# Transformer layer with compressed and windowed attention, gated branch, merged output projection

A Trainium2 kernel in raw Bass, and a series of changes to it. Each change is traced through the code, then its result is given.

The sync engine streams the weights, apart from the gate columns, as granules of 256 rows by 512 columns into the `RING = 4` slots of `raw`; the scalar engine copies each into `w_hi`, the vector engine subtracts to form `w_lo`, and the tensor engine adds three products per row block and token tile into the PSUM tensor `acc`. The counters `raw_landed`, `hi_ready`, `lo_ready` and `granule_used` order these four streams, with splits running `AHEAD = 3` granules early. The attention of one head is spread over the 16 slices of a weight half by `attend`, which uses the single-bank PSUM tensors `ps_s`, `ps_t` and `ps_o` and counts finished results in `o_added`. In the last projection the scalar engine sums squares, the Pool engine applies `g_post` to all but the last 512 columns, and the vector engine scales by `y_rstd` and adds the residual. The sync engine stores the pieces as `out_ready` rises.

## The inputs

The reference program's inputs, by name, type and shape:

~~~text
x: float32 [1, 256, 4096]
rel_bias: float32 [32, 16]
pre_norm: float32 [1, 4096]
w_in: float32 [1, 4096, 21552]
cmp_pe_k: float32 [1, 32, 128]
cmp_w1_k: float32 [1, 4096, 128]
cmp_w2_k: float32 [1, 128, 128]
cmp_pe_v: float32 [1, 32, 128]
cmp_w1_v: float32 [1, 4096, 128]
cmp_w2_v: float32 [1, 128, 128]
w_out_a: float32 [1, 2048, 4096]
sgu_norm: float32 [1, 2048]
sgu_w: float32 [1, 16, 128, 128]
sgu_b: float32 [1, 16, 128]
w_out_b: float32 [1, 2048, 4096]
w_out: float32 [1, 4096, 4096]
post_norm: float32 [1, 4096]
~~~

## The kernel

This version passes the check below. Parts that the changes do not touch are left out, as marked.

~~~python
from contextlib import ExitStack
import numpy as np
import concourse.bass as bass
from concourse import mybir
F32 = mybir.dt.float32
F32R = mybir.dt.float32r
ALU = mybir.AluOpType
ACT = mybir.ActivationFunctionType
AX = mybir.AxisListType
ds = bass.ds
P = 128
T = 256
NT = T // P
D = 4096
KD = D // P
HEADS, GROUPS, DH = 16, 4, 128
AW = HEADS * DH
KV = GROUPS * DH
BW = 2048
BG = 16
NGATE = 3 * HEADS
L_CMP, STRIDE = 32, 16
NC = (T - L_CMP) // STRIDE + 1
BUCKETS, MAX_DIST = 32, 128
WINDOW, L_SEL, N_SEL = 512, 64, 16
EPS = 1e-6
MASKED = -1e30
SCALE = float(DH) ** -0.5
S_LATE = (slice(0, T), slice(NC, NC + T))
S_EARLY = (slice(T, T + P), slice(2 * NC + T, 2 * NC + T + P))
S_CMP = (slice(NC + T, 2 * NC + T), slice(0, NC))
CMP_SHIFT = P // STRIDE
CMP_SEEN = (P - L_CMP) // STRIDE + 1
assert CMP_SHIFT + CMP_SEEN == NC
assert T <= WINDOW and T // L_SEL <= N_SEL
C_Q, C_KV, C_GATE = 0, AW, AW + 6 * KV
C_ZA = C_GATE + NGATE
C_U, C_V, C_ZB = C_ZA + AW, C_ZA + AW + BW, C_ZA + AW + 2 * BW
C_MA = C_ZA + AW + 3 * BW
IN_WIDTH = C_MA + 2 * D
NB = 512
KG = 2
GE = KG * NB
RING = 4
AHEAD = 3
SL = KD // KG
YSL = AW // P // KG
LANE = 32
GATE_KT = 8
GATE_SL = KD // GATE_KT
H_CMP, H_KV, H_Q, H_U, H_V, H_ZB, H_ZA, H_M, H_Y, H_W = 0, 2, 6, 10, 14, 18, 22, 26, 42, 58
G_GATE = SL * H_U
WARM = 22
MIX_SLOT = 4
def granule_of(half):
    if half <= H_Q + 3:
        return SL * half
    if half <= H_Y:
        return SL * half + GATE_SL
    if half <= H_W:
        return granule_of(H_Y) + YSL * (half - H_Y)
    return granule_of(H_W) + SL * (half - H_W)
G_END = granule_of(H_W) + SL * (D // NB)
def buckets():
    n = np.arange(T, dtype=np.int32)
    exact = BUCKETS // 2
    nf = np.maximum(n, 1).astype(np.float32)
    large = exact + (np.log(nf / np.float32(exact)) / np.float32(np.log(MAX_DIST / exact))
                     * np.float32(BUCKETS - exact)).astype(np.int32)
    return np.where(n < exact, n, np.minimum(large, BUCKETS - 1))
def selectors():
    b = buckets()
    falling = np.zeros((BUCKETS + 1, 2 * T), np.float32)
    rising = np.zeros((BUCKETS + 1, 2 * T), np.float32)
    for i in range(2 * T):
        dist = T - 1 - i
        falling[b[dist] if dist >= 0 else BUCKETS, i] = 1.0
        dist = i - T
        rising[b[dist] if dist >= 0 else BUCKETS, i] = 1.0
    return np.concatenate([falling, rising], axis=1)
def wait(eng, sem, value):
    if isinstance(value, int) and value <= 0:
        return
    eng.wait_ge(sem, value)
def layer_kernel(nc, x_nat, x_t, rel_bias, pre_norm_t, w_in, pe_t, w1_k, w2_k, w1_v, w2_v, w_out_a,
                 sgu_norm, sgu_w_t, sgu_b_t, w_out_b, w_out, post_norm, select, any_valid, out):
    m_dram = nc.dram_tensor("merge_gates", (2 * D // NB, P, NT, NB), F32, kind="Internal").ap()
    fall_dram = nc.dram_tensor("bias_falling", (HEADS, 2 * T), F32, kind="Internal")
    bias_dram = nc.dram_tensor("bias_tiles", (HEADS, P, T), F32, kind="Internal").ap()
    with ExitStack() as ctx:
        def sb(name, shape, dt=F32, stack=ctx):
            return stack.enter_context(nc.sbuf_tensor(name, shape, dt))
        def sem(name):
            return ctx.enter_context(nc.semaphore(name))
# ... lines 95 to 164 left out
        acc = ctx.enter_context(nc.psum_tensor("acc", [P, 2, NT, 512], F32))
        ps_s = ctx.enter_context(nc.psum_tensor("ps_s", [P, 512], F32))
        ps_t = ctx.enter_context(nc.psum_tensor("ps_t", [P, 512], F32))
        ps_o = ctx.enter_context(nc.psum_tensor("ps_o", [P, 512], F32))
        ps_x = ctx.enter_context(nc.psum_tensor("ps_x", [P, 512], F32))
        raw_landed = [sem(f"raw_landed{s}") for s in range(RING)]
        hi_ready, lo_ready = sem("hi_ready"), sem("lo_ready")
        first_landed, first_hi, first_lo = sem("first_landed"), sem("first_hi"), sem("first_lo")
        granule_used = sem("granule_used")
        evac_act, evac_dve = sem("evac_act"), sem("evac_dve")
        xt_landed = [sem(f"xt_landed{s}") for s in range(SL)]
        g_landed, ident_made, eps_made = sem("g_landed"), sem("ident_made"), sem("eps_made")
        h_hi, h_lo = sem("h_hi"), sem("h_lo")
        xn_landed = [sem(f"xn_landed{s}") for s in range(4)]
# ... lines 179 to 210 left out
        def gate_parts(slot):
            return w_hi[:, slot, 0:GATE_KT * 2 * NGATE].rearrange("p (k b n) -> p k b n", k=GATE_KT, b=2)
        def gate_raw(slot):
            return raw[:, slot, 0:GATE_KT * NGATE].rearrange("p (k n) -> p k n", k=GATE_KT)
        def is_gate(g):
            return isinstance(g, int) and G_GATE <= g < G_GATE + GATE_SL
        pieces = [(j, c, n) for c, n in ((0, 512), (512, 1024), (1536, 1024), (2560, 1024), (3584, 512))
                  for j in range(NT)]
        assert sum(n for _, _, n in pieces) == NT * D
        block = ctx.enter_context(nc.Block())
        @block.sync
        def _(sp):
            def load(g, slot, w, row, col, kt=KG, width=NB):
                pitch = w.shape[1]
                offset = col + row * pitch
                if not isinstance(offset, int):
                    offset = sp.snap(offset)
                wait(sp, lo_ready, g - RING + 1)
                src = bass.AP(w.tensor, offset, [[pitch, P], [P * pitch, kt], [1, width]])
                sp.dma_start(raw[:, slot, 0:kt * width].rearrange("p (a n) -> p a n", a=kt), src
                             ).then_inc(raw_landed[slot], 16)
            def half(g, w, col, n=SL):
                for s in range(n):
                    load(g + s, s % RING, w, s * KG * P, col)
            sp.dma_start(g_pre, pre_norm_t).then_inc(g_landed, 16)
            for s in range(SL):
                sp.dma_start(xt_raw[s].rearrange("p (a t) -> p a t", a=KG),
                             x_t[s * KG * P:(s + 1) * KG * P, :].rearrange("(a p) t -> p a t", p=P)
                             ).then_inc(xt_landed[s], 16)
                if s == 0:
                    for k, sem_ in enumerate((first_landed, raw_landed[0])):
                        sp.dma_start(raw[:, 0, k * NB:(k + 1) * NB], w_in[k * P:(k + 1) * P, C_KV:C_KV + NB]
                                     ).then_inc(sem_, 16)
                else:
                    load(s, s % RING, w_in, s * KG * P, C_KV)
            half(SL, w_in, C_KV + KV)
            with sp.Fori(0, 2) as i:
                for par in range(2):
                    half(granule_of(H_KV + par) + 2 * SL * i, w_in, (C_KV + 2 * KV + par * KV) + 2 * KV * i)
            with sp.Fori(0, 2) as i:
                for par in range(2):
                    half(granule_of(H_Q + par) + 2 * SL * i, w_in, (C_Q + par * NB) + 2 * NB * i)
            for s in range(GATE_SL):
                load(G_GATE + s, s % RING, w_in, s * GATE_KT * P, C_GATE, GATE_KT, NGATE)
            for h0, col in ((H_U, C_U), (H_V, C_V), (H_ZB, C_ZB), (H_ZA, C_ZA)):
                with sp.Fori(0, 2) as i:
                    for par in range(2):
                        half(granule_of(h0 + par) + 2 * SL * i, w_in, (col + par * NB) + 2 * NB * i)
            with sp.Fori(0, D // NB) as i:
                for par in range(2):
                    half(granule_of(H_M + par) + 2 * SL * i, w_in, (C_MA + par * NB) + 2 * NB * i)
            with sp.Fori(0, D // NB) as i:
                for par, w in enumerate((w_out_a, w_out_b)):
                    half(granule_of(H_Y + par) + 2 * YSL * i, w, i * NB, YSL)
            with sp.Fori(0, D // NB // 2) as i:
                for par in range(2):
                    half(granule_of(H_W + par) + 2 * SL * i, w_out, par * NB + 2 * NB * i)
            out_t = out[0].rearrange("(a p) n -> p a n", p=P)
            for k, (j, c, n) in enumerate(pieces):
                sp.wait_ge(out_ready, k + 1)
                sp.dma_start(out_t[:, j, c:c + n], y[:, j, c:c + n]).then_inc(out_stored, 16)
            sp.wait_ge(out_stored, 16 * len(pieces))
        @block.gpsimd
        def _(pool):
            pool.memset(ident[:], 0.0).then_inc(ident_made, 1)
            pool.wait_ge(ident_made, 1)
            pool.affine_select(out=ident[:], in_=ident[:], compare_op=ALU.not_equal, fill=1.0, base=0,
# ... lines 278 to 292 left out
            pool.dma_start(bias_dram, bass.AP(fall_dram, P - 1, [[2 * T, HEADS], [-1, P], [1, T]])
                           ).then_inc(bias_stored, 16)
            pool.wait_ge(h_lo, KD)
            for i, (w1_d, w2_d) in enumerate(((w1_k, w2_k), (w1_v, w2_v))):
                for c in range(4):
# ... lines 298 to 361 left out
            def load_gates(c, k):
                pool.dma_start(m_in[:, k], m_dram[ds(k * (D // NB) + c, 1)].rearrange("c p a n -> p (c a) n")
                               ).then_inc(m_loaded[k], 16)
# ... lines 365 to 373 left out
            pool.wait_ge(merge_steps, 5 * (D // NB))
            def load_residual(cols):
                pool.dma_start(g_post[:, cols], post_norm[cols].partition_broadcast(P)).then_inc(gpost_landed, 16)
                pool.dma_start(x_res[:, :, cols], x_nat[:, cols].rearrange("(a p) n -> p a n", p=P)
                               ).then_inc(res_landed, 16)
            with pool.Fori(0, D // NB - 1) as c:
                cols = ds(c * NB, NB)
                load_residual(cols)
                pool.wait_ge(gpost_landed, 16 * c + 16)
                pool.wait_ge(y_squared, 2 * c + 2)
                for j in range(NT):
                    pool.tensor_tensor(y[:, j, cols], y[:, j, cols], g_post[:, cols],
                                       ALU.mult).then_inc(y_weighted, 1)
            load_residual(slice(D - NB, D))
        @block.scalar
        def _(act):
            def split(g, slot):
                act.wait_ge(raw_landed[slot], 16 + 4 * (g - slot))
                wait(act, granule_used, g - RING + 1)
                if is_gate(g):
                    act.activation(gate_parts(slot)[:, :, 0, :], gate_raw(slot), ACT.Copy).then_inc(hi_ready, 1)
                    return
                act.activation(w_hi[:, slot, :], raw[:, slot, :], ACT.Copy).then_inc(hi_ready, 1)
            def split_h(s):
                act.wait_ge(xt_landed[s], 16)
                for a in range(KG):
                    kt = KG * s + a
                    act.activation(a_hi[:, kt, :], xt_raw[s][:, a * T:(a + 1) * T], ACT.Copy,
                                   scale=g_pre[:, kt:kt + 1]).then_inc(h_hi, 1)
            def half_end(g_end):
                act.wait_ge(granule_used, g_end)
            def to_sbuf(dest, pair, func=ACT.Copy, sem_=None, scale=None):
                for j in range(NT):
                    ins = act.activation(dest(j), acc[:, pair, j, :], func, scale=rstd[:, j:j + 1])
                    if j == NT - 1:
                        ins.then_inc(evac_act, 1)
                    elif sem_ is not None:
                        ins.then_inc(sem_, 1)
                return ins
            def attend(k, h, par):
# ... lines 414 to 424 left out
                        rows, width = (P, 3 * P) if b < 2 else (LANE + NC, P)
                        act.activation(probs_t[0:rows, 0:width], ps_t[0:rows, 0:width], ACT.Copy
                                       ).then_inc(probs_copied, 1)
            act.wait_ge(eps_made, 1)
            act.activation(root[:, 0:1], eps[:], ACT.Copy)
            act.wait_ge(g_landed, 16)
            split_h(0)
            act.wait_ge(first_landed, 16)
            act.activation(w_hi[:, 0, 0:NB], raw[:, 0, 0:NB], ACT.Copy).then_inc(first_hi, 1)
            act.wait_ge(raw_landed[0], 16)
            act.activation(w_hi[:, 0, NB:GE], raw[:, 0, NB:GE], ACT.Copy).then_inc(hi_ready, 1)
            for s in range(1, AHEAD):
                split_h(s)
                split(s, s)
            for par in range(2):
                for k in range(SL):
                    if par == 0 and k + AHEAD < SL:
                        split_h(k + AHEAD)
                    split(SL * par + k + AHEAD, (k + AHEAD) % RING)
                if par == 0:
                    act.wait_ge(x_mean, 1)
                    act.wait_ge(eps_made, 1)
                    act.activation(root[:], mean[:], ACT.Sqrt, bias=eps[:, 0:1], scale=1.0 / D).then_inc(x_root, 1)
                    act.wait_ge(x_rstd, 1)
                half_end(SL * (par + 1))
# ... lines 450 to 475 left out
            act.wait_ge(granule_used, G_GATE + GATE_SL)
            act.activation(gates_t, ps_x[0:2 * NGATE, 0:T], ACT.Copy).then_inc(gates_t_copied, 1)
            act.wait_ge(gate_turned, 1)
            for j in range(NT):
                act.activation(gates[:, j, :], ps_x[:, T + j * NGATE:T + (j + 1) * NGATE], ACT.Sigmoid,
                               scale=rstd[:, j:j + 1]).then_inc(gate_act, 1)
            def head_half(sec, par, i, dest, func):
                g0 = granule_of(H_U + 4 * sec + par) + 2 * SL * i
# ... lines 484 to 522 left out
            def turn_hi(q):
                act.wait_ge(o_turned, q + 1)
                dest = (b_hi if q < 16 else o_hi)[:, q % 16, :]
                act.activation(dest, (ps_s if q % 2 == 0 else ps_t)[:, 0:T], ACT.Copy).then_inc(o_hi_done, 1)
            merge_gate_half(0, turn_hi)
            with act.Fori(1, D // NB) as i:
                merge_gate_half(i, None)
            def merged_hi(c, q):
                act.wait_ge(m_turned, 4 * c + q + 1)
                act.activation(a_hi[:, ds(4 * c + q, 1), :].rearrange("p a t -> p (a t)"),
                               (ps_s if q % 2 == 0 else ps_t)[:, 0:T], ACT.Copy).then_inc(m_hi_done, 1)
            def y_half(c, first_):
                g0 = granule_of(H_Y) + 2 * YSL * c
                for k in range(2 * YSL):
                    split(g0 + k + AHEAD, (k + AHEAD) % RING)
                    if not first_ and 2 <= k < 6:
                        merged_hi(c - 1, k - 2)
            y_half(0, True)
            with act.Fori(1, D // NB) as c:
                y_half(c, False)
            def w_half(c, par, last_merged=False):
                g0 = granule_of(H_W) + SL * c
                for k in range(SL):
                    split(g0 + k + AHEAD, (k + AHEAD) % RING)
                    if last_merged and 2 <= k < 6:
                        merged_hi(D // NB - 1, k - 2)
                half_end(g0 + SL)
                if last_merged:
                    act.wait_ge(merge_steps, 5 * (D // NB))
                for j in range(NT):
                    act.activation(y[:, j, ds(c * NB, NB)], acc[:, par, j, :], ACT.Copy)
                    wait(act, y_squared, 2 * c + (j - 1))
                    act.activation(junk[:, j, :], acc[:, par, j, :], ACT.Square,
                                   accum_out=y_ss[:, j, ds(c, 1)]).then_inc(y_squared, 1)
            w_half(0, 0, last_merged=True)
            w_half(1, 1)
            with act.Fori(1, D // NB // 2 - 1) as i:
                for par in range(2):
                    w_half(2 * i + par, par)
            w_half(D // NB - 2, 0)
            last = D // NB - 1
            for k in range(SL - AHEAD):
                split(granule_of(H_W) + SL * last + k + AHEAD, (k + AHEAD) % RING)
            act.activation(root[:, 0:1], eps[:], ACT.Sqrt)
            for j in range(NT):
                act.wait_ge(last_tile, j + 1)
                act.wait_ge(y_squared, 2 * last + j - 1)
                act.activation(junk[:, j, :], acc[:, 1, j, :], ACT.Square,
                               accum_out=y_ss[:, j, last:last + 1]).then_inc(y_squared, 1)
            act.wait_ge(y_mean, 1)
            act.activation(root[:], mean[:], ACT.Sqrt, bias=eps[:, 0:1], scale=1.0 / D).then_inc(y_root, 1)
        @block.vector
        def _(dve):
            def split(g, slot):
                dve.wait_ge(hi_ready, g + 1)
                if is_gate(g):
                    hi, lo = (gate_parts(slot)[:, :, b, :] for b in range(2))
                    dve.tensor_tensor(lo, gate_raw(slot), hi.bitcast(F32), ALU.subtract).then_inc(lo_ready, 1)
                    return
                dve.tensor_tensor(w_lo[:, slot, :], raw[:, slot, :], w_hi[:, slot, :].bitcast(F32), ALU.subtract
                                  ).then_inc(lo_ready, 1)
            def split_h(s):
                for a in range(KG):
                    kt = KG * s + a
                    dve.wait_ge(h_hi, kt + 1)
                    dve.scalar_tensor_tensor(out=a_lo[:, kt, :], in0=xt_raw[s][:, a * T:(a + 1) * T],
                                             scalar=g_pre[:, kt:kt + 1], in1=a_hi[:, kt, :].bitcast(F32),
                                             op0=ALU.mult, op1=ALU.subtract).then_inc(h_lo, 1)
            def square_x(k):
                dve.wait_ge(xn_landed[k % 4], 16 * (k // 4 + 1))
                dve.tensor_tensor_reduce(x_sq[k % 4], x_sq[k % 4], x_sq[k % 4], 1.0, 0.0, ALU.mult, ALU.add,
                                         x_ss[:, k % 2, k // 2:k // 2 + 1]).then_inc(x_squared, 1)
            def turned_to(dest, m):
                dve.wait_ge(turned, m + 1)
                for a, ps in enumerate((ps_t, ps_o)):
                    dve.tensor_copy(dest[:, 2 * a:2 * a + 2, :], ps[:].rearrange("p (g t) -> p g t", g=2)
                                    ).then_inc(turned_copied, 1)
            def attend(k, h, par, sec, i):
                for b, slot in enumerate((1, 5, 9)):
                    n = 3 * h + b
                    if k == slot:
# ... lines 604 to 618 left out
                        else:
                            for j in range(NT):
                                dve.scalar_tensor_tensor(
                                    out=scores[:, LANE * j:LANE * j + NC], in0=ps_s[:, S_CMP[j]], scalar=SCALE,
                                    in1=cmp_bias[:, j, :, ds(h, 1)].rearrange("p n a -> p (n a)"),
                                    op0=ALU.mult, op1=ALU.add).then_inc(biased, 1)
                            both = scores[:, 0:NT * LANE].rearrange("p (j n) -> p j n", j=NT)[:, :, 0:NC]
                            dve.wait_ge(biased, 2 * n + 2)
                            dve.tensor_reduce(neg_max[:], both, AX.X, ALU.max, negate=True).then_inc(maxed, 2)
                    if k == slot + 5:
                        dve.wait_ge(probs_ready, 2 * n + 2)
                        dve.reciprocal(recip[:], sums[:, b, :]).then_inc(coef_steps, 1)
                        dve.wait_ge(coef_steps, 2 * n + 1)
                        dve.tensor_tensor(coef[:], recip[:],
# ... lines 633 to 636 left out
                        for j in range(NT):
                            pv = (ps_t if b == 2 and j == 1 else ps_o)[:, j * DH:(j + 1) * DH]
                            o_h = q_o[:, ds(h, 1), j * DH:(j + 1) * DH].rearrange("p a d -> p (a d)")
                            if b == 0:
                                dve.tensor_scalar(o_h, pv, coef[:, j:j + 1], None, ALU.mult
                                                  ).then_inc(o_added, 1)
                            else:
                                dve.wait_ge(o_added, 2 * n)
                                dve.scalar_tensor_tensor(out=o_h, in0=pv, scalar=coef[:, j:j + 1], in1=o_h, op0=ALU.mult,
                                                         op1=ALU.add).then_inc(o_added, 1)
            def mix(m):
                dve.wait_ge(gated, m + 1)
                for q in range(4):
                    grp, j = 2 * m + q // 2, q % 2
                    cols = slice(grp * P, (grp + 1) * P)
                    dve.scalar_tensor_tensor(out=u_b[:, j, cols], in0=ps_x[:, q * P:(q + 1) * P],
                                             scalar=sgu_bias[:, grp:grp + 1], in1=u_b[:, j, cols],
                                             op0=ALU.add, op1=ALU.mult).then_inc(mixed, 1)
            dve.memset(eps[:], EPS).then_inc(eps_made, 1)
            dve.memset(rel[BUCKETS:BUCKETS + 1, :], MASKED).then_inc(rel_masked, 1)
            split_h(0)
            for cols, hi_there, lo_there in ((slice(0, NB), first_hi, first_lo), (slice(NB, GE), hi_ready, lo_ready)):
                dve.wait_ge(hi_there, 1)
                dve.tensor_tensor(w_lo[:, 0, cols], raw[:, 0, cols], w_hi[:, 0, cols].bitcast(F32), ALU.subtract
                                  ).then_inc(lo_there, 1)
            for s in range(1, AHEAD):
                split_h(s)
                split(s, s)
            for par in range(2):
                for k in range(SL):
                    if par == 0 and k + AHEAD < SL:
                        split_h(k + AHEAD)
# ... lines 669 to 672 left out
                        dve.wait_ge(cmpb_done, 1)
                        dve.tensor_copy(cmp_bias[:, 1].rearrange("p n h -> p (n h)"), ps_x[:, 0:NC * HEADS]
                                        ).then_inc(cmpb_copied, 1)
                        dve.tensor_copy(cmp_bias[:, 0, 0:CMP_SEEN].rearrange("p n h -> p (n h)"),
                                        ps_x[:, CMP_SHIFT * HEADS:NC * HEADS]).then_inc(cmpb_copied, 1)
                        dve.memset(cmp_bias[:, 0, CMP_SEEN:NC], MASKED).then_inc(cmpb_copied, 1)
                    if par == 0 and k >= 8:
                        square_x(k - 8)
                    if par == 1 and k == 6:
                        turned_to(cmp_t[:, 0], 0)
                if par == 0:
                    dve.wait_ge(x_squared, 8)
                    dve.tensor_reduce(mean[:], x_ss[:], AX.X, ALU.add).then_inc(x_mean, 1)
                    dve.wait_ge(x_root, 1)
                    dve.reciprocal(rstd[:], root[:]).then_inc(x_rstd, 1)
            def add_embedding(kv, half_):
                dve.wait_ge(turned_copied, 4)
                dve.wait_ge(cmpw_landed[kv], 96)
                kvt = cmp_t[:, kv].rearrange("p g (j r) -> p (g j) r", r=STRIDE)
                dest = late[kv].rearrange("p (j r) -> p j r", r=STRIDE) if half_ else kvt
                emb = pe[kv][:, half_ * STRIDE:(half_ + 1) * STRIDE].rearrange("p (a r) -> p a r", a=1)
                dve.tensor_tensor(dest, kvt, emb.broadcast_to([P, GROUPS * T // STRIDE, STRIDE]), ALU.add
                                  ).then_inc(pe_added, 1)
# ... lines 696 to 730 left out
            own = gates[:, 0, :].rearrange("p (h b) -> p h b", b=3)[:, :, 0]
            dve.tensor_scalar(own, own, valid[:, 0:1], None, ALU.mult).then_inc(gate_valid, 1)
            dve.wait_ge(gate_valid, 1)
            with dve.Fori(0, 2) as i:
# ... lines 735 to 777 left out
            def turn_lo(q):
                dve.wait_ge(o_hi_done, q + 1)
                hi, lo = (b_hi, b_lo) if q < 16 else (o_hi, o_lo)
                dve.tensor_tensor(lo[:, q % 16, :], (ps_s if q % 2 == 0 else ps_t)[:, 0:T],
                                  hi[:, q % 16, :].bitcast(F32), ALU.subtract).then_inc(o_lo_done, 1)
            for par in range(2):
                g0 = granule_of(H_M + par)
# ... lines 785 to 794 left out
            def merged_lo(c, q):
                dve.wait_ge(m_hi_done, 4 * c + q + 1)
                kt = ds(4 * c + q, 1)
                dve.tensor_tensor(a_lo[:, kt, :].rearrange("p a t -> p (a t)"), (ps_s if q % 2 == 0 else ps_t)[:, 0:T],
                                  a_hi[:, kt, :].rearrange("p a t -> p (a t)").bitcast(F32), ALU.subtract
                                  ).then_inc(m_lo_done, 1)
            def y_half(c, first_):
# ... lines 802 to 819 left out
                dve.wait_ge(merge_steps, 5 * c + 4)
                dve.tensor_tensor(merged, merged, part_a, ALU.add).then_inc(merge_steps, 1)
            y_half(0, True)
            with dve.Fori(1, D // NB) as c:
# ... lines 824 to 830 left out
                for k in range(SL):
                    split(g0 + SL * c + k + AHEAD, (k + AHEAD) % RING)
            last = D // NB - 1
            for k in range(SL - AHEAD):
                split(g0 + SL * last + k + AHEAD, (k + AHEAD) % RING)
            dve.wait_ge(gpost_landed, 16 * (D // NB))
            def weight_last(j):
                dve.wait_ge(y_squared, 2 * last + j + 1)
                dve.tensor_tensor(y[:, j, last * NB:], acc[:, 1, j, :], g_post[:, last * NB:], ALU.mult
                                  ).then_inc(last_weighted, 1)
            weight_last(0)
            dve.wait_ge(y_squared, 2 * (D // NB))
            dve.tensor_reduce(mean[:], y_ss[:], AX.X, ALU.add).then_inc(y_mean, 1)
            dve.wait_ge(y_root, 1)
            dve.reciprocal(y_rstd[:], root[:]).then_inc(y_rs, 1)
            dve.wait_ge(y_rs, 1)
            dve.wait_ge(res_landed, 16 * (D // NB))
            for k, (j, c, n) in enumerate(pieces):
                if k == 3:
                    weight_last(1)
                dve.wait_ge(y_weighted, 2 * min((c + n) // NB, last))
                if c + n > last * NB:
                    dve.wait_ge(last_weighted, 2)
                dve.scalar_tensor_tensor(out=y[:, j, c:c + n], in0=y[:, j, c:c + n], scalar=y_rstd[:, j:j + 1],
                                         in1=x_res[:, j, c:c + n], op0=ALU.mult, op1=ALU.add
                                         ).then_inc(out_ready, 1)
        @block.tensor
        def _(pe_):
            def granule(g, slot, pair, s, n, hi, lo):
                pe_.wait_ge(lo_ready, g + 1)
                for a in range(KG):
                    kt = KG * s + a
                    wh, wl = (w[:, slot, a * NB:(a + 1) * NB] for w in (w_hi, w_lo))
                    for j in range(NT):
                        tok = slice(j * P, (j + 1) * P)
                        dst = acc[:, pair, j, :]
                        pe_.matmul(dst, hi[:, kt, tok], wh, start=(kt == 0), stop=False)
                        pe_.matmul(dst, hi[:, kt, tok], wl, start=False, stop=False)
                        last = pe_.matmul(dst, lo[:, kt, tok], wh, start=False, stop=(kt == KG * n - 1))
                last.then_inc(granule_used, 1)
            assert KG == 2
            def first_granule():
                pe_.wait_ge(h_hi, KG)
                for a in range(KG):
                    pe_.wait_ge((first_hi, hi_ready)[a], 1)
                    for j in range(NT):
                        pe_.matmul(acc[:, 0, j, :], a_hi[:, a, j * P:(j + 1) * P], w_hi[:, 0, a * NB:(a + 1) * NB],
                                   start=(a == 0), stop=False)
                pe_.wait_ge(h_lo, KG)
                for a in range(KG):
                    pe_.wait_ge((first_lo, lo_ready)[a], 1)
                    wh, wl = (w[:, 0, a * NB:(a + 1) * NB] for w in (w_hi, w_lo))
                    for j in range(NT):
                        tok = slice(j * P, (j + 1) * P)
                        pe_.matmul(acc[:, 0, j, :], a_hi[:, a, tok], wl, start=False, stop=False)
                        last = pe_.matmul(acc[:, 0, j, :], a_lo[:, a, tok], wh, start=False, stop=False)
                last.then_inc(granule_used, 1)
            def last_granule():
                pe_.wait_ge(lo_ready, G_END)
                for j in range(NT):
                    for a in range(KG):
                        kt = KD - KG + a
                        wh, wl = (w[:, RING - 1, a * NB:(a + 1) * NB] for w in (w_hi, w_lo))
                        tok = slice(j * P, (j + 1) * P)
                        pe_.matmul(acc[:, 1, j, :], a_hi[:, kt, tok], wh, start=False, stop=False)
                        pe_.matmul(acc[:, 1, j, :], a_hi[:, kt, tok], wl, start=False, stop=False)
                        last = pe_.matmul(acc[:, 1, j, :], a_lo[:, kt, tok], wh, start=False, stop=(a == KG - 1))
                    last.then_inc(last_tile, 1)
            def transposes(par):
                for grp in range(GROUPS):
                    for j in range(NT):
                        ps = (ps_t, ps_o)[grp // 2]
                        col = (grp % 2) * T + j * P
                        last = pe_.transpose(ps[:, col:col + P], stage[:, par, j, grp * P:(grp + 1) * P], ident[:])
                last.then_inc(turned, 1)
            def attend(k, h, sec, par):
                for b, slot in enumerate((0, 4, 8)):
# ... lines 908 to 922 left out
                    if k == slot + 3:
                        pe_.wait_ge(probs_ready, 2 * n + 2)
                        if first_:
                            pe_.wait_ge(turned_copied, 16)
                        else:
                            pe_.wait_ge(probs_copied, n)
                        if b < 2:
                            for c in range(3):
                                last = pe_.transpose(ps_t[:, c * P:(c + 1) * P], scores[:, c * P:(c + 1) * P],
                                                     ident[:])
                        else:
                            last = pe_.transpose(ps_t[:, 0:P], scores[:, 0:P], ident[:])
                        last.then_inc(probs_turned, 1)
                    if k == slot + 5:
                        pe_.wait_ge(probs_copied, n + 1)
                        if not first_:
                            pe_.wait_ge(o_added, 2 * n)
                        if b < 2:
                            v = v_n[:, b, :, sec * DH:(sec + 1) * DH]
                            pe_.matmul(ps_o[:, 0:DH], probs_t[:, T:T + P], v[:, 0, :], start=True, stop=True)
                            pe_.matmul(ps_o[:, DH:2 * DH], probs_t[:, 0:P], v[:, 0, :], start=True, stop=False)
                            last = pe_.matmul(ps_o[:, DH:2 * DH], probs_t[:, P:T], v[:, 1, :], start=False,
                                              stop=True)
                        else:
                            for j in range(NT):
                                rows = slice(LANE * j, LANE * j + NC)
                                last = pe_.matmul((ps_o, ps_t)[j][:, j * DH:(j + 1) * DH], probs_t[rows, 0:P],
                                                  vc[rows, sec * DH:(sec + 1) * DH], start=True, stop=True)
                        last.then_inc(pv_done, 1)
                if k == SL - 1:
                    pe_.wait_ge(o_added, 6 * h + 6)
            pe_.wait_ge(ident_made, 2)
            for _warm in range(WARM):
                pe_.transpose(ps_t[:, 0:P], ident[:], ident[:])
            first_granule()
            for par in range(2):
                for s in range(SL):
                    if par == 0 and s == 0:
                        continue
                    if par == 0:
                        pe_.wait_ge(h_lo, KG * (s + 1))
                    granule(SL * par + s, s % RING, par, s, SL, a_hi, a_lo)
                    if par == 0 and s == 1:
# ... lines 966 to 968 left out
                                   ).then_inc(fall_done, 1)
                        for n in range(NC):
                            off = 2 * T + T + P - STRIDE * n - (L_CMP - 1)
                            last = pe_.matmul(ps_x[:, n * HEADS:(n + 1) * HEADS], pick[:, off:off + P], rel,
                                              start=True, stop=True)
                        last.then_inc(cmpb_done, 1)
                    if par == 1 and s == 5:
                        pe_.wait_ge(evac_act, 1)
                        transposes(0)
            for i in range(2):
                for par in range(2):
                    pe_.wait_ge(evac_act, (H_KV + par - 1) + 2 * i)
                    for s in range(SL):
# ... lines 982 to 1001 left out
            def compress_k():
                pe_.wait_ge(turned_copied, 8)
                pe_.wait_ge(hid_act, 1)
                pe_.matmul(ps_t[:, 0:GROUPS * NC], w2[0], hid[0], start=True, stop=True).then_inc(cmp_done, 1)
            def compress_v():
                pe_.wait_ge(hid_act, 2)
                for j in range(NT):
                    for grp in range(GROUPS):
                        last = pe_.matmul(ps_o[LANE * j:LANE * j + NC, grp * DH:(grp + 1) * DH],
                                          hid[1][:, grp * NC:(grp + 1) * NC], w2[1], start=True, stop=True)
                last.then_inc(cmp_done, 1)
# ... lines 1013 to 1033 left out
            for s in range(GATE_SL):
                pe_.wait_ge(lo_ready, G_GATE + s + 1)
                for a in range(GATE_KT):
                    kt = GATE_KT * s + a
# ... lines 1038 to 1102 left out
            def turn_merged(c, q):
                pe_.wait_ge(merge_steps, 5 * c + 5)
                if q >= 2:
                    pe_.wait_ge(m_lo_done, 4 * c + q - 1)
                ps = ps_s if q % 2 == 0 else ps_t
                for j in range(NT):
                    last = pe_.transpose(ps[:, j * P:(j + 1) * P], merged[:, j, q * P:(q + 1) * P], ident[:])
                last.then_inc(m_turned, 1)
            def y_half(c, first_):
                for k, (hi, lo) in enumerate(((o_hi, o_lo), (b_hi, b_lo))):
                    if first_:
                        pe_.wait_ge(m_act, 4 * (D // NB) - 2 + 2 * k)
                    else:
                        pe_.wait_ge(merge_steps, 5 * c - 3 + 2 * k)
                    for s in range(YSL):
                        granule((granule_of(H_Y) + YSL * k + s) + 2 * YSL * c, s % RING, k, s, YSL, hi, lo)
                        if not first_ and k == 0 and 1 <= s < 5:
                            turn_merged(c - 1, s - 1)
            pe_.wait_ge(o_lo_done, 2 * AW // P)
            y_half(0, True)
            with pe_.Fori(1, D // NB) as c:
                y_half(c, False)
            def w_half(c, par, first_=False, n=SL):
                if first_:
                    pe_.wait_ge(merge_steps, 5 * (D // NB) - 3)
                for s in range(n):
                    if first_ and s == SL - 2:
                        pe_.wait_ge(m_lo_done, KD)
                    if first_ and s == 0:
                        pe_.wait_ge(m_lo_done, KD - 4)
                    granule((granule_of(H_W) + s) + SL * c, s % RING, par, s, SL, a_hi, a_lo)
                    if first_ and 1 <= s < 5:
                        turn_merged(D // NB - 1, s - 1)
# ... lines 1136 to 1138 left out
            with pe_.Fori(1, D // NB // 2 - 1) as i:
                for par in range(2):
                    pe_.wait_ge(y_squared, 4 * i - 2 + 2 * par)
                    w_half(2 * i + par, par)
            for c in (D // NB - 2, D // NB - 1):
                pe_.wait_ge(y_squared, 2 * c - 2)
                w_half(c, c % 2, n=SL if c % 2 == 0 else SL - 1)
            last_granule()
GATE = (1, 2, 0)
_OUT = ((1, T, D), "float32")
def kernel(**inputs):
    import concourse.bacc as bacc
    from concourse.bass_utils import run_bass_kernel_spmd
    a = {k: np.asarray(v) for k, v in inputs.items()}
    arrays = {
        "x_nat": a["x"][0],
        "x_t": np.ascontiguousarray(a["x"][0].T),
        "rel_bias": a["rel_bias"],
        "pre_norm_t": np.ascontiguousarray(a["pre_norm"][0].reshape(KD, P).T),
        "w_in": a["w_in"][0],
        "pe_t": np.ascontiguousarray(np.stack([a["cmp_pe_k"][0].T, a["cmp_pe_v"][0].T])),
        "w1_k": a["cmp_w1_k"][0], "w2_k": a["cmp_w2_k"][0],
        "w1_v": a["cmp_w1_v"][0], "w2_v": a["cmp_w2_v"][0],
        "w_out_a": a["w_out_a"][0],
        "sgu_norm": a["sgu_norm"][0],
        "sgu_w_t": np.ascontiguousarray(a["sgu_w"][0].transpose(2, 0, 1)),
        "sgu_b_t": np.ascontiguousarray(a["sgu_b"][0].T),
        "w_out_b": a["w_out_b"][0],
        "w_out": a["w_out"][0],
        "post_norm": a["post_norm"][0],
        "select": selectors(),
        "any_valid": (np.arange(P) >= L_CMP - 1).astype(np.float32).reshape(P, 1),
    }
    nc = bacc.Bacc("TRN2", target_bir_lowering=False, num_devices=1)
    args = [nc.dram_tensor(f"in_{n}", v.shape, mybir.dt.from_np(v.dtype), kind="ExternalInput").ap()
            for n, v in arrays.items()]
    args.append(nc.dram_tensor("out_dram", _OUT[0], F32, kind="ExternalOutput").ap())
    layer_kernel(nc, *args)
    feeds = {f"in_{n}": np.ascontiguousarray(v) for n, v in arrays.items()}
    return run_bass_kernel_spmd(nc, [feeds], core_ids=[0]).results[0]["out_dram"]
~~~

## The check

Each version is built for the chip and then run in the instruction-level simulator with its race detector on. The run must end, and the outputs must be finite and agree with the reference within bounds. A version can fail by a data race (a PSUM bank conflict among them), a semaphore race, a deadlock, NaN or inf, wrong values, a read of memory that it has not written, or a refusal by the build. The simulator fills memory that was never written with NaN and refuses most reads of bytes that still belong to an earlier tile.

## Change 1, to the kernel above

~~~diff
--- before.py
+++ after.py
@@ -214,8 +214,8 @@
             return raw[:, slot, 0:GATE_KT * NGATE].rearrange("p (k n) -> p k n", k=GATE_KT)
         def is_gate(g):
             return isinstance(g, int) and G_GATE <= g < G_GATE + GATE_SL
-        pieces = [(j, c, n) for c, n in ((0, 512), (512, 1024), (1536, 1024), (2560, 1024), (3584, 512))
-                  for j in range(NT)]
+        pieces = [(j, c, n) for j in range(NT)
+                  for c, n in ((0, 512), (512, 1024), (1536, 1024), (2560, 1024), (3584, 512))]
         assert sum(n for _, _, n in pieces) == NT * D
         block = ctx.enter_context(nc.Block())
         @block.sync
@@ -563,14 +563,15 @@
             last = D // NB - 1
             for k in range(SL - AHEAD):
                 split(granule_of(H_W) + SL * last + k + AHEAD, (k + AHEAD) % RING)
-            act.activation(root[:, 0:1], eps[:], ACT.Sqrt)
+            act.activation(y_rstd[:, 0:1], eps[:], ACT.Sqrt)
             for j in range(NT):
                 act.wait_ge(last_tile, j + 1)
                 act.wait_ge(y_squared, 2 * last + j - 1)
                 act.activation(junk[:, j, :], acc[:, 1, j, :], ACT.Square,
                                accum_out=y_ss[:, j, last:last + 1]).then_inc(y_squared, 1)
-            act.wait_ge(y_mean, 1)
-            act.activation(root[:], mean[:], ACT.Sqrt, bias=eps[:, 0:1], scale=1.0 / D).then_inc(y_root, 1)
+                act.wait_ge(y_mean, j + 1)
+                act.activation(root[:, j:j + 1], mean[:, j:j + 1], ACT.Sqrt, bias=eps[:, 0:1], scale=1.0 / D
+                               ).then_inc(y_root, 1)
         @block.vector
         def _(dve):
             def split(g, slot):
@@ -834,23 +835,19 @@
             for k in range(SL - AHEAD):
                 split(g0 + SL * last + k + AHEAD, (k + AHEAD) % RING)
             dve.wait_ge(gpost_landed, 16 * (D // NB))
-            def weight_last(j):
-                dve.wait_ge(y_squared, 2 * last + j + 1)
-                dve.tensor_tensor(y[:, j, last * NB:], acc[:, 1, j, :], g_post[:, last * NB:], ALU.mult
-                                  ).then_inc(last_weighted, 1)
-            weight_last(0)
-            dve.wait_ge(y_squared, 2 * (D // NB))
-            dve.tensor_reduce(mean[:], y_ss[:], AX.X, ALU.add).then_inc(y_mean, 1)
-            dve.wait_ge(y_root, 1)
-            dve.reciprocal(y_rstd[:], root[:]).then_inc(y_rs, 1)
-            dve.wait_ge(y_rs, 1)
             dve.wait_ge(res_landed, 16 * (D // NB))
-            for k, (j, c, n) in enumerate(pieces):
-                if k == 3:
-                    weight_last(1)
+            for j, c, n in pieces:
+                if c == 0:
+                    dve.wait_ge(y_squared, 2 * last + j + 1)
+                    dve.tensor_reduce(mean[:, j:j + 1], y_ss[:, j, :], AX.X, ALU.add).then_inc(y_mean, 1)
+                    dve.wait_ge(y_root, j + 1)
+                    dve.reciprocal(y_rstd[:, j:j + 1], root[:, j:j + 1]).then_inc(y_rs, 1)
+                    dve.wait_ge(y_rs, j + 1)
                 dve.wait_ge(y_weighted, 2 * min((c + n) // NB, last))
                 if c + n > last * NB:
-                    dve.wait_ge(last_weighted, 2)
+                    dve.tensor_tensor(y[:, j, last * NB:], acc[:, 1, j, :], g_post[:, last * NB:], ALU.mult
+                                      ).then_inc(last_weighted, 1)
+                    dve.wait_ge(last_weighted, j + 1)
                 dve.scalar_tensor_tensor(out=y[:, j, c:c + n], in0=y[:, j, c:c + n], scalar=y_rstd[:, j:j + 1],
                                          in1=x_res[:, j, c:c + n], op0=ALU.mult, op1=ALU.add
                                          ).then_inc(out_ready, 1)
@@ -885,16 +882,19 @@
                         pe_.matmul(acc[:, 0, j, :], a_hi[:, a, tok], wl, start=False, stop=False)
                         last = pe_.matmul(acc[:, 0, j, :], a_lo[:, a, tok], wh, start=False, stop=False)
                 last.then_inc(granule_used, 1)
-            def last_granule():
-                pe_.wait_ge(lo_ready, G_END)
+            def last_granules():
                 for j in range(NT):
-                    for a in range(KG):
-                        kt = KD - KG + a
-                        wh, wl = (w[:, RING - 1, a * NB:(a + 1) * NB] for w in (w_hi, w_lo))
-                        tok = slice(j * P, (j + 1) * P)
-                        pe_.matmul(acc[:, 1, j, :], a_hi[:, kt, tok], wh, start=False, stop=False)
-                        pe_.matmul(acc[:, 1, j, :], a_hi[:, kt, tok], wl, start=False, stop=False)
-                        last = pe_.matmul(acc[:, 1, j, :], a_lo[:, kt, tok], wh, start=False, stop=(a == KG - 1))
+                    for s in range(SL - RING, SL):
+                        if j == 0:
+                            pe_.wait_ge(lo_ready, G_END - SL + s + 1)
+                        for a in range(KG):
+                            kt = KG * s + a
+                            wh, wl = (w[:, s % RING, a * NB:(a + 1) * NB] for w in (w_hi, w_lo))
+                            tok = slice(j * P, (j + 1) * P)
+                            pe_.matmul(acc[:, 1, j, :], a_hi[:, kt, tok], wh, start=False, stop=False)
+                            pe_.matmul(acc[:, 1, j, :], a_hi[:, kt, tok], wl, start=False, stop=False)
+                            last = pe_.matmul(acc[:, 1, j, :], a_lo[:, kt, tok], wh, start=False,
+                                              stop=(kt == KD - 1))
                     last.then_inc(last_tile, 1)
             def transposes(par):
                 for grp in range(GROUPS):
@@ -1142,8 +1142,8 @@
                     w_half(2 * i + par, par)
             for c in (D // NB - 2, D // NB - 1):
                 pe_.wait_ge(y_squared, 2 * c - 2)
-                w_half(c, c % 2, n=SL if c % 2 == 0 else SL - 1)
-            last_granule()
+                w_half(c, c % 2, n=SL if c % 2 == 0 else SL - RING)
+            last_granules()
 GATE = (1, 2, 0)
 _OUT = ((1, T, D), "float32")
 def kernel(**inputs):
~~~

The change finishes the output one token tile at a time, computing `mean`, `root` and `y_rstd` per `j`, and moves the last `RING` granules into `last_granules`, run tile by tile. Two things are to be checked: whether every wait on `granule_used` and `lo_ready` can be met without increments from those granules, and whether the early `Sqrt` write to `y_rstd[:, 0:1]` is ordered against its other accesses.

With `n=SL - RING`, the last half runs `granule` for s = 0 to 11, so `granule_used` ends at G_END - 16 + 12 = G_END - 4. The largest request for it comes from the scalar engine's `split` of granule G_END - 1, which waits for `g - RING + 1` = G_END - 4. `last_granules` asks `lo_ready` for G_END - 3 up to G_END, one per vector split, and each split waits on `hi_ready`. Slots 0 to 3 therefore fill with no increment from `last_granules`.

The early `Sqrt` into `y_rstd[:, 0:1]` stands before tile 0's `ACT.Square` in the scalar engine's strict FIFO queue. That square raises `y_squared` to 15, the vector reduce answers with `y_mean` 1, the `Sqrt` of `root[:, 0:1]` with `y_root` 1, and then `dve.reciprocal` writes `y_rstd[:, 0:1]`. Its reader follows `dve.wait_ge(y_rs, j + 1)`.

Tile 1 repeats the chain with `y_squared` 16 and counts of 2, on column 1. Each wait is answered by a step that precedes it, and the two writes of column 0 are ordered.

Verdict: it passes the check.

Result: the version passed the check.

## Change 2, to the kernel above

~~~diff
--- before.py
+++ after.py
@@ -50,7 +50,7 @@
 GATE_SL = KD // GATE_KT
 H_CMP, H_KV, H_Q, H_U, H_V, H_ZB, H_ZA, H_M, H_Y, H_W = 0, 2, 6, 10, 14, 18, 22, 26, 42, 58
 G_GATE = SL * H_U
-WARM = 22
+WARM = 10
 MIX_SLOT = 4
 def granule_of(half):
     if half <= H_Q + 3:
@@ -214,8 +214,8 @@
             return raw[:, slot, 0:GATE_KT * NGATE].rearrange("p (k n) -> p k n", k=GATE_KT)
         def is_gate(g):
             return isinstance(g, int) and G_GATE <= g < G_GATE + GATE_SL
-        pieces = [(j, c, n) for c, n in ((0, 512), (512, 1024), (1536, 1024), (2560, 1024), (3584, 512))
-                  for j in range(NT)]
+        pieces = [(j, c, n) for j in range(NT)
+                  for c, n in ((0, 512), (512, 1024), (1536, 1024), (2560, 1024), (3584, 512))]
         assert sum(n for _, _, n in pieces) == NT * D
         block = ctx.enter_context(nc.Block())
         @block.sync
@@ -237,12 +237,7 @@
                 sp.dma_start(xt_raw[s].rearrange("p (a t) -> p a t", a=KG),
                              x_t[s * KG * P:(s + 1) * KG * P, :].rearrange("(a p) t -> p a t", p=P)
                              ).then_inc(xt_landed[s], 16)
-                if s == 0:
-                    for k, sem_ in enumerate((first_landed, raw_landed[0])):
-                        sp.dma_start(raw[:, 0, k * NB:(k + 1) * NB], w_in[k * P:(k + 1) * P, C_KV:C_KV + NB]
-                                     ).then_inc(sem_, 16)
-                else:
-                    load(s, s % RING, w_in, s * KG * P, C_KV)
+                load(s, s % RING, w_in, s * KG * P, C_KV)
             half(SL, w_in, C_KV + KV)
             with sp.Fori(0, 2) as i:
                 for par in range(2):
@@ -428,12 +423,7 @@
             act.wait_ge(eps_made, 1)
             act.activation(root[:, 0:1], eps[:], ACT.Copy)
             act.wait_ge(g_landed, 16)
-            split_h(0)
-            act.wait_ge(first_landed, 16)
-            act.activation(w_hi[:, 0, 0:NB], raw[:, 0, 0:NB], ACT.Copy).then_inc(first_hi, 1)
-            act.wait_ge(raw_landed[0], 16)
-            act.activation(w_hi[:, 0, NB:GE], raw[:, 0, NB:GE], ACT.Copy).then_inc(hi_ready, 1)
-            for s in range(1, AHEAD):
+            for s in range(AHEAD):
                 split_h(s)
                 split(s, s)
             for par in range(2):
@@ -654,12 +644,7 @@
                                              op0=ALU.add, op1=ALU.mult).then_inc(mixed, 1)
             dve.memset(eps[:], EPS).then_inc(eps_made, 1)
             dve.memset(rel[BUCKETS:BUCKETS + 1, :], MASKED).then_inc(rel_masked, 1)
-            split_h(0)
-            for cols, hi_there, lo_there in ((slice(0, NB), first_hi, first_lo), (slice(NB, GE), hi_ready, lo_ready)):
-                dve.wait_ge(hi_there, 1)
-                dve.tensor_tensor(w_lo[:, 0, cols], raw[:, 0, cols], w_hi[:, 0, cols].bitcast(F32), ALU.subtract
-                                  ).then_inc(lo_there, 1)
-            for s in range(1, AHEAD):
+            for s in range(AHEAD):
                 split_h(s)
                 split(s, s)
             for par in range(2):
@@ -676,9 +661,10 @@
                         dve.tensor_copy(cmp_bias[:, 0, 0:CMP_SEEN].rearrange("p n h -> p (n h)"),
                                         ps_x[:, CMP_SHIFT * HEADS:NC * HEADS]).then_inc(cmpb_copied, 1)
                         dve.memset(cmp_bias[:, 0, CMP_SEEN:NC], MASKED).then_inc(cmpb_copied, 1)
-                    if par == 0 and k >= 8:
-                        square_x(k - 8)
-                    if par == 1 and k == 6:
+                    if par == 0 and k >= 12:
+                        square_x(2 * (k - 12))
+                        square_x(2 * (k - 12) + 1)
+                    if par == 1 and k == 4:
                         turned_to(cmp_t[:, 0], 0)
                 if par == 0:
                     dve.wait_ge(x_squared, 8)
@@ -841,13 +827,12 @@
             weight_last(0)
             dve.wait_ge(y_squared, 2 * (D // NB))
             dve.tensor_reduce(mean[:], y_ss[:], AX.X, ALU.add).then_inc(y_mean, 1)
+            weight_last(1)
             dve.wait_ge(y_root, 1)
             dve.reciprocal(y_rstd[:], root[:]).then_inc(y_rs, 1)
             dve.wait_ge(y_rs, 1)
             dve.wait_ge(res_landed, 16 * (D // NB))
-            for k, (j, c, n) in enumerate(pieces):
-                if k == 3:
-                    weight_last(1)
+            for j, c, n in pieces:
                 dve.wait_ge(y_weighted, 2 * min((c + n) // NB, last))
                 if c + n > last * NB:
                     dve.wait_ge(last_weighted, 2)
@@ -868,17 +853,16 @@
                         pe_.matmul(dst, hi[:, kt, tok], wl, start=False, stop=False)
                         last = pe_.matmul(dst, lo[:, kt, tok], wh, start=False, stop=(kt == KG * n - 1))
                 last.then_inc(granule_used, 1)
-            assert KG == 2
             def first_granule():
+                pe_.wait_ge(hi_ready, 1)
                 pe_.wait_ge(h_hi, KG)
                 for a in range(KG):
-                    pe_.wait_ge((first_hi, hi_ready)[a], 1)
                     for j in range(NT):
                         pe_.matmul(acc[:, 0, j, :], a_hi[:, a, j * P:(j + 1) * P], w_hi[:, 0, a * NB:(a + 1) * NB],
                                    start=(a == 0), stop=False)
                 pe_.wait_ge(h_lo, KG)
+                pe_.wait_ge(lo_ready, 1)
                 for a in range(KG):
-                    pe_.wait_ge((first_lo, lo_ready)[a], 1)
                     wh, wl = (w[:, 0, a * NB:(a + 1) * NB] for w in (w_hi, w_lo))
                     for j in range(NT):
                         tok = slice(j * P, (j + 1) * P)
@@ -972,7 +956,7 @@
                             last = pe_.matmul(ps_x[:, n * HEADS:(n + 1) * HEADS], pick[:, off:off + P], rel,
                                               start=True, stop=True)
                         last.then_inc(cmpb_done, 1)
-                    if par == 1 and s == 5:
+                    if par == 1 and s == 3:
                         pe_.wait_ge(evac_act, 1)
                         transposes(0)
             for i in range(2):
~~~

The change loads and splits granule 0 whole, shortens the warm-up, pairs the `square_x` calls, moves `transposes(0)` and `turned_to` two slices earlier, and reorders `weight_last(1)` and `pieces`. Two things are to be checked: whether `raw_landed[0]`, `hi_ready` and `lo_ready` cover all of granule 0 in `first_granule`, and whether the waits on `evac_act` and `turned` at the new slices form no cycle.

`load` for s = 0 moves two row blocks of 512 columns into `raw[:, 0, :]` and adds 16 to `raw_landed[0]`; its own wait, for -3, is skipped. The scalar `split(0, 0)` waits for 16, fills all of `w_hi[:, 0, :]` and sets `hi_ready` to 1. The vector split waits for that 1, fills all of `w_lo[:, 0, :]` and sets `lo_ready` to 1. `first_granule` waits for each before reading the matching buffer, so both halves are covered.

`to_sbuf`, which adds to `evac_act`, scales by `rstd`; before it come `half_end(16)`, `x_mean` and `x_rstd`. Granules 0 to 15 precede the tensor engine's wait, and two `square_x` calls at each of k = 12 to 15 give `x_squared` its 8. `transposes(0)` follows granule 19. At k = 4, where `turned_to` waits for `turned`, the scalar engine splits granule 23, which needs `granule_used` 20; granule 19 supplies that before the transposes. No wait here points back at itself.

`weight_last(1)` now precedes the loop over `pieces`, so `last_weighted` is 2 when it is asked for.

Verdict: it passes the check.

Result: the version passed the check.

## Change 3, on top of change 2

~~~diff
--- before.py
+++ after.py
@@ -169,7 +169,6 @@
         ps_x = ctx.enter_context(nc.psum_tensor("ps_x", [P, 512], F32))
         raw_landed = [sem(f"raw_landed{s}") for s in range(RING)]
         hi_ready, lo_ready = sem("hi_ready"), sem("lo_ready")
-        first_landed, first_hi, first_lo = sem("first_landed"), sem("first_hi"), sem("first_lo")
         granule_used = sem("granule_used")
         evac_act, evac_dve = sem("evac_act"), sem("evac_dve")
         xt_landed = [sem(f"xt_landed{s}") for s in range(SL)]
@@ -214,8 +213,8 @@
             return raw[:, slot, 0:GATE_KT * NGATE].rearrange("p (k n) -> p k n", k=GATE_KT)
         def is_gate(g):
             return isinstance(g, int) and G_GATE <= g < G_GATE + GATE_SL
-        pieces = [(j, c, n) for j in range(NT)
-                  for c, n in ((0, 512), (512, 1024), (1536, 1024), (2560, 1024), (3584, 512))]
+        pieces = [(j, c, n) for c, n in ((0, 512), (512, 1024), (1536, 1024), (2560, 1024), (3584, 512))
+                  for j in range(NT)]
         assert sum(n for _, _, n in pieces) == NT * D
         block = ctx.enter_context(nc.Block())
         @block.sync
@@ -915,7 +914,7 @@
                                 last = pe_.transpose(ps_t[:, c * P:(c + 1) * P], scores[:, c * P:(c + 1) * P],
                                                      ident[:])
                         else:
-                            last = pe_.transpose(ps_t[:, 0:P], scores[:, 0:P], ident[:])
+                            last = pe_.transpose(ps_t[0:LANE + NC, 0:P], scores[:, 0:LANE + NC], ident[:])
                         last.then_inc(probs_turned, 1)
                     if k == slot + 5:
                         pe_.wait_ge(probs_copied, n + 1)
~~~

The change drops the three unused semaphores, restores the column-major `pieces`, and narrows the `b == 2` transpose to `LANE + NC` columns of `scores` and as many partitions of `ps_t`. Two things are to be checked: whether `ps_t[0:LANE + NC, 0:P]` covers all that the copy to `probs_t` and the later matmuls read, and whether `out_ready` counts pieces in the order in which the stores take them.

LANE + NC is 32 + 15 = 47. The narrowed transpose turns 47 columns of `scores` over 128 tokens into `ps_t[0:47, 0:128]`. For `b == 2` the scalar copy sets `rows, width` to `(LANE + NC, P)`, which is rows 0 to 46 and 128 columns, exactly what was written. The products then take `probs_t[rows, 0:P]` with rows 0:15 for j = 0 and 32:47 for j = 1, and the highest row is 46. Dropping partitions 47 to 127 of that transpose removes data that neither step takes, and `probs_turned` and `probs_copied` still order the write, the copy and the products.

The vector loop and the store loop walk the same ten-entry list `pieces`. The vector engine adds one to `out_ready` per entry, and the sync engine waits for `k + 1` before storing entry k, so the column-major order is shared. Both `weight_last` calls come before the loop, so `last_weighted` is already 2 at the two pieces ending at 4096. `y_weighted` is asked for 2, 6, 10, 14 and 14, and seven Pool trips of two make 14.

Verdict: it passes the check.

Result: the version passed the check.

## Change 4, on top of change 3

~~~diff
--- before.py
+++ after.py
@@ -631,7 +631,8 @@
                                                   ).then_inc(o_added, 1)
                             else:
                                 dve.wait_ge(o_added, 2 * n)
-                                dve.scalar_tensor_tensor(out=o_h, in0=pv, scalar=coef[:, j:j + 1], in1=o_h, op0=ALU.mult,
+                                dve.scalar_tensor_tensor(out=o_h, in0=ps_o[:, j * DH:(j + 1) * DH],
+                                                         scalar=coef[:, j:j + 1], in1=o_h, op0=ALU.mult,
                                                          op1=ALU.add).then_inc(o_added, 1)
             def mix(m):
                 dve.wait_ge(gated, m + 1)
@@ -819,14 +820,13 @@
             for k in range(SL - AHEAD):
                 split(g0 + SL * last + k + AHEAD, (k + AHEAD) % RING)
             dve.wait_ge(gpost_landed, 16 * (D // NB))
-            def weight_last(j):
-                dve.wait_ge(y_squared, 2 * last + j + 1)
+            dve.wait_ge(y_squared, 2 * last)
+            for j in range(NT):
+                dve.wait_ge(last_tile, j + 1)
                 dve.tensor_tensor(y[:, j, last * NB:], acc[:, 1, j, :], g_post[:, last * NB:], ALU.mult
                                   ).then_inc(last_weighted, 1)
-            weight_last(0)
             dve.wait_ge(y_squared, 2 * (D // NB))
             dve.tensor_reduce(mean[:], y_ss[:], AX.X, ALU.add).then_inc(y_mean, 1)
-            weight_last(1)
             dve.wait_ge(y_root, 1)
             dve.reciprocal(y_rstd[:], root[:]).then_inc(y_rs, 1)
             dve.wait_ge(y_rs, 1)
@@ -929,11 +929,9 @@
                         else:
                             for j in range(NT):
                                 rows = slice(LANE * j, LANE * j + NC)
-                                last = pe_.matmul((ps_o, ps_t)[j][:, j * DH:(j + 1) * DH], probs_t[rows, 0:P],
+                                last = pe_.matmul(ps_o[:, j * DH:(j + 1) * DH], probs_t[rows, 0:P],
                                                   vc[rows, sec * DH:(sec + 1) * DH], start=True, stop=True)
                         last.then_inc(pv_done, 1)
-                if k == SL - 1:
-                    pe_.wait_ge(o_added, 6 * h + 6)
             pe_.wait_ge(ident_made, 2)
             for _warm in range(WARM):
                 pe_.transpose(ps_t[:, 0:P], ident[:], ident[:])
~~~

The change puts both `b == 2` products in `ps_o`, removes the `o_added` wait ending `attend`, and gates the last weighting on `last_tile` instead of each tile's `y_squared`. Two things are to be checked: whether later accesses to `ps_o` and `q_o` remain ordered behind `o_added`, and whether the vector read of `acc[:, 1, j, :]` is properly ordered against the other engines' accesses to that bank.

Each head adds six to `o_added`. The next head's first write of `ps_o` follows `pe_.wait_ge(o_added, 2 * n)`, which is 6h, except in head 2, where `first_` is true again and the chain through `maxed` and `probs_ready` orders it, and for `b` above 0 the update of `q_o` waits on the same counter, so vector reads between heads are covered. The two `b == 2` products are a different pair. Their operands start at partitions 0 (rows 0:15) and 32 (rows 32:47), which are two row tiles, and both outputs, `ps_o[:, 0:128]` and `ps_o[:, 128:256]`, now lie in the one 2 KiB bank of `ps_o` over all partitions.

The loop issues them with no wait between, and `pv_done` follows the second. The Trainium skill (PSUM — Partial Sum Buffer) says different row tiles may not write one bank and quadrant at the same time; from 4 fp32 columns this is a collision, and here there are 128.

The read of `acc[:, 1, j, :]` is a second fault: the vector multiply and the scalar `ACT.Square` are both released by `last_tile` at `j + 1` and can read one bank together. It lies in the last output half, after every head, so `ps_o` breaks first.

Verdict: it fails with a data race.

Result: the version failed with a data race.

~~~text
PsumBankConflict: PSUM bank conflict (core 0): PE WRITE(ps_o) and the earlier PE WRITE(ps_o) both use PSUM bank 6, partitions 0-31, and nothing orders them: the earlier instruction is PE instruction #2337 and engine PE is only synchronized with PE instructions through #2312. PSUM collision: two Tensor Engine matmuls from different row tiles (stationary operands at SBUF partitions 0 and 32, tiling mode 32x128) write the same PSUM bank quadrant (partitions 0-127 and 0-127) without ordering. The PE array runs different row tiles of one tiling mode concurrently; on trn2 this is NRT error 1004 (PSUM_COLLISION) at 4 or more fp32 columns per matmul and silently wrong sums at 1-2 columns. Order the two with a semaphore wait, or put them on different banks. (neuron-cc's scheduler fences such pairs, in a pass concourse does not run; Tile serializes the accesses to each PSUM bank.)
[cut]
~~~

## Change 5, on top of change 3

~~~diff
--- before.py
+++ after.py
@@ -909,12 +909,14 @@
                             pe_.wait_ge(turned_copied, 16)
                         else:
                             pe_.wait_ge(probs_copied, n)
+                            if b == 0:
+                                pe_.wait_ge(o_added, 2 * n)
                         if b < 2:
                             for c in range(3):
                                 last = pe_.transpose(ps_t[:, c * P:(c + 1) * P], scores[:, c * P:(c + 1) * P],
                                                      ident[:])
                         else:
-                            last = pe_.transpose(ps_t[0:LANE + NC, 0:P], scores[:, 0:LANE + NC], ident[:])
+                            last = pe_.transpose(ps_t[:, 0:P], scores[:, 0:P], ident[:])
                         last.then_inc(probs_turned, 1)
                     if k == slot + 5:
                         pe_.wait_ge(probs_copied, n + 1)
~~~

The change adds an `o_added` wait before the `b == 0` transposes of every head but heads 0 and 2, and widens the `b == 2` transpose back to `scores[:, 0:P]` and all partitions of `ps_t`. Two things are to be checked: whether `o_added` can reach `2 * n` before that wait without a cycle, and whether all of `scores[:, 0:P]` has been written when the widened transpose reads it.

For head h the index is n = 3h at `b == 0`, so the added wait asks for `2 * n` = 6h. The vector engine adds two per branch, six per head, and head h - 1 ends with `o_added` at 6h. The tensor engine's own line at k = SL - 1 of that head, `pe_.wait_ge(o_added, 6 * h + 6)`, has already waited for the same 6(h - 1) + 6 = 6h. Those increments come from products issued by k = 13 of head h - 1, so none of them needs head h's transposes, and the new wait closes no circle.

Within one head the `b < 2` transposes take `scores[:, c * P:(c + 1) * P]` for c = 0, 1, 2 after `probs_ready`, so columns 0 to 127 hold probabilities before branch 2. Branch 2 replaces columns 0:15 and 32:47; the others keep branch 1's values. The widened transpose puts those in `ps_t` rows 15:32 and 47:128. The copy moves rows 0:47, and the products read rows 0:15 and 32:47 only, so older values reach no result. `probs_copied` at n orders the wider write of `ps_t` behind the copy for branch 1.

Verdict: it passes the check.

Result: the version passed the check.

## Change 6, to the kernel above

~~~diff
--- before.py
+++ after.py
@@ -877,8 +877,8 @@
                         pe_.matmul(acc[:, 0, j, :], a_hi[:, a, j * P:(j + 1) * P], w_hi[:, 0, a * NB:(a + 1) * NB],
                                    start=(a == 0), stop=False)
                 pe_.wait_ge(h_lo, KG)
+                pe_.wait_ge(lo_ready, 1)
                 for a in range(KG):
-                    pe_.wait_ge((first_lo, lo_ready)[a], 1)
                     wh, wl = (w[:, 0, a * NB:(a + 1) * NB] for w in (w_hi, w_lo))
                     for j in range(NT):
                         tok = slice(j * P, (j + 1) * P)
@@ -972,7 +972,7 @@
                             last = pe_.matmul(ps_x[:, n * HEADS:(n + 1) * HEADS], pick[:, off:off + P], rel,
                                               start=True, stop=True)
                         last.then_inc(cmpb_done, 1)
-                    if par == 1 and s == 5:
+                    if par == 1 and s == 3:
                         pe_.wait_ge(evac_act, 1)
                         transposes(0)
             for i in range(2):
~~~

The change replaces the per-half waits on `first_lo` and `lo_ready` in `first_granule` with one `lo_ready` wait, and moves `transposes(0)` from slice 5 to slice 3 while `turned_to` stays put. Two things are to be checked: whether `lo_ready` at 1 implies that `w_lo[:, 0, 0:NB]` is written, and whether `evac_act` reaches 1 at slice 3 without needing later tensor-engine work.

The vector engine fills slot 0 with two subtractions: columns 0:512 adding to `first_lo`, then columns 512:1024 adding to `lo_ready`. The Trainium skill (PSUM — Partial Sum Buffer) calls VectorE's queue strict FIFO, so `lo_ready` at 1 comes with the later subtraction and the first half stands before it. The one wait now precedes both `a` passes, while the `w_hi` products keep their own waits on `first_hi` and `hi_ready`. The second subtraction needs `hi_ready` 1 and `raw_landed[0]` at 16, neither of which depends on the tensor engine.

`evac_act` is added by `to_sbuf` on its last tile, scaled by `rstd`. Before it the scalar engine needs `half_end(16)`, `x_mean` and `x_rstd`. Granules 0 to 15 supply `granule_used` 16, and eight `square_x` calls at k = 8 to 15 supply `x_squared` 8. At slice 3 the tensor engine has already issued granules 0 to 19, so this chain asks nothing of the slices after the transposes. The vector engine's `turned_to` at k = 6 finds `turned` raised by slice 3's transposes, before granule 20, and copies from `ps_t` and `ps_o` behind that count.

Verdict: it passes the check.

Result: the version passed the check.
